# A change to a kernel

A Trainium2 kernel in raw Bass. Each change is traced through the code before it is run; then its result is given, and at the end why.

## The inputs

From the reference program:

~~~python
D_MODEL = 1024
BATCH = 1
SEQ = 256
DEPTH = 2
GRID_W = 64
CTX_LEN = 256
N_MIXERS = 4
Q_BLOCK = 128
CHUNK = 64
ROPE_THETA = 10000.0
NORM_EPS = 1e-6
N_MOD = 9
D_FF = 2816
DIFF_HEADS = 8
DIFF_HEAD_DIM = D_MODEL // DIFF_HEADS // 2
RET_HEADS = 4
RET_KEY_DIM = D_MODEL // RET_HEADS
RET_VAL_DIM = 2 * D_MODEL // RET_HEADS
HGRN_EXPAND = 128
HGRN_HEADS = D_MODEL // HGRN_EXPAND
HGRN_KEY_DIM = HGRN_EXPAND
HGRN_VAL_DIM = D_MODEL // HGRN_HEADS
GQA_HEAD_DIM = 128
GQA_Q_HEADS = D_MODEL // GQA_HEAD_DIM
GQA_KV_HEADS = 2
GQA_GROUP = GQA_Q_HEADS // GQA_KV_HEADS
kernel_name = "hybrid_interleaved_diffusion_trunk"
_drawn_inputs = setup_inputs
def setup_inputs(seed: int = 0) -> dict:
    key = jax.random.key(seed)
    ks = jax.random.split(key, 32)
    D, F = D_MODEL, D_FF
    cnt = [len(range(m, DEPTH, N_MIXERS)) for m in range(N_MIXERS)]
    nA, nB, nC, nD = cnt
    def nrm(i, shape, scale):
        return jax.random.normal(ks[i], shape, jnp.float32) * scale
    gqa_in = D + 2 * GQA_KV_HEADS * GQA_HEAD_DIM
    return {
        "x": nrm(0, (BATCH, SEQ, D), 1.0),
        "c": nrm(1, (BATCH, D), 1.0),
        "ctx": nrm(2, (BATCH, CTX_LEN, D), 1.0),
        "c_ctx": nrm(3, (D,), 1.0),
        "mod_w": nrm(4, (DEPTH, D, N_MOD * D), 0.5 * D ** -0.5),
        "mod_b": nrm(5, (DEPTH, N_MOD * D), 0.02),
        "ffn1_w13": nrm(6, (DEPTH, D, 2 * F), D ** -0.5),
        "ffn1_w2": nrm(7, (DEPTH, F, D), F ** -0.5),
        "ffn2_w13": nrm(8, (DEPTH, D, 2 * F), D ** -0.5),
        "ffn2_w2": nrm(9, (DEPTH, F, D), F ** -0.5),
        "diff_w_in": nrm(10, (nA, D, 3 * D), D ** -0.5),
        "diff_w_out": nrm(11, (nA, D, D), D ** -0.5),
        "diff_lambda": nrm(12, (nA, 4, DIFF_HEAD_DIM), 0.1),
        "diff_subln_g": 1.0 + nrm(13, (nA, 2 * DIFF_HEAD_DIM), 0.02),
        "ret_w_in": nrm(14, (nB, D, 6 * D), D ** -0.5),
        "ret_w_out": nrm(15, (nB, 2 * D, D), (2 * D) ** -0.5),
        "ret_decay_exp": 5.0 + jnp.arange(RET_HEADS, dtype=jnp.float32) + nrm(16, (nB, 2, RET_HEADS), 0.1),
        "hgrn_w_in": nrm(17, (nC, D, 5 * D), D ** -0.5),
        "hgrn_w_out": nrm(18, (nC, D, D), D ** -0.5),
        "hgrn_lb_logits": nrm(19, (DEPTH, D), 0.1),
        "hgrn_norm_g": 1.0 + nrm(20, (nC, HGRN_VAL_DIM), 0.02),
        "gqa_w_in": nrm(21, (nD, D, gqa_in), D ** -0.5),
        "gqa_w_out": nrm(22, (nD, D, D), D ** -0.5),
        "gqa_q_norm_g": 1.0 + nrm(23, (nD, GQA_HEAD_DIM), 0.02),
        "gqa_k_norm_g": 1.0 + nrm(24, (nD, GQA_HEAD_DIM), 0.02),
        "final_norm_g": 1.0 + nrm(25, (D,), 0.02),
    }
def setup_inputs(seed=0):
    import zlib
    import numpy as np
    out = dict(_drawn_inputs(seed))
    spreads = {}
    factors = {'diff_lambda': 3.766, 'diff_subln_g': 8.0, 'final_norm_g': 2.808}
    for name, (base, spread) in spreads.items():
        noise = np.random.default_rng([zlib.crc32(name.encode()), seed]).standard_normal(out[name].shape)
        drawn = base * np.exp(spread * noise) if base else spread * noise
        out[name] = __import__('jax').numpy.asarray(drawn.astype(out[name].dtype))
    for name, factor in factors.items():
        out[name] = (out[name] * factor).astype(out[name].dtype)
    return out
~~~

## The kernel

This version passes the check below. Parts that the changes do not touch are left out, as marked.

~~~python
from contextlib import ExitStack
import concourse.bass as bass
from concourse import mybir
import numpy as np
ALU = mybir.AluOpType
ACT = mybir.ActivationFunctionType
AX = mybir.AxisListType
F32 = mybir.dt.float32
F32R = mybir.dt.float32r
P = 128
D = 1024
DT = D // P
LAT = 256
CTX = 256
TOK = LAT + CTX
TT = TOK // P
F = 2816
FT = F // P
DEPTH = 2
N_MOD = 9
MODT = N_MOD * DT
EPS = 1e-6
GRID_W = 64
THETA = 10000.0
CW = 256
W2_ROWS = (6, 5, 6, 5)
UP_PAIRS = F // CW
DH = 8
DD = 64
LAM_INIT = 0.8 - 0.6 * float(np.exp(np.float64(0.0)))
# ... lines 31 to 40 stand in the diff
    t = np.arange(n_tokens, dtype=np.float32)
    row, col = np.floor(t / GRID_W).astype(np.float32), np.mod(t, GRID_W).astype(np.float32)
    inv = np.float32(THETA) ** (-np.arange(nq, dtype=np.float32) * np.float32(2.0) / np.float32(head_dim // 2))
    cos, sin = [], []
    for pos in (row, col):
# ... lines 46 to 60 left out
C_KEEP = 3 * P + LAT
C_DROPE = C_KEEP
C_RROPE = C_DROPE + 2 * LAT
# ... lines 64 to 83 stand in the diff
        else:
            add("ret_q", q=2, s=2)
            add("ret_k", q=2, s=2)
            add("ret_v", q=4, s=4)
            add("ret_attn")
            add("ret_gate", q=4, s=4, x=16)
# ... lines 90 to 98 stand in the diff
        return t[:, i, :]
    return t[:, bass.ds(i, 1), :].rearrange("p a b -> p (a b)")
def trunk(nc, x, c, ctx_in, c_ctx, mod_w, mod_b, f1_w13, f1_w2, f2_w13, f2_w2, diff_w_in, diff_w_out,
# ... lines 102 to 104 left out
    with ExitStack() as stack:
        def sb(name, shape, dt=F32, where=stack):
            return where.enter_context(nc.sbuf_tensor(name, shape, dt))
        def sem(name):
            return stack.enter_context(nc.semaphore(name))
        hT = sb("hT", [P, DT, TOK])
        xh = sb("xh", [P, DT, TOK], F32R)
# ... lines 112 to 115 left out
        tmp = sb("tmp", [P, 5, TOK])
        keep = sb("keep", [P, C_KEEP])
        ones = sb("ones", [P, P])
        modT = sb("modT", [P, DEPTH * MODT, 2])
        modb = sb("modb", [P, DEPTH * MODT])
        cond = sb("cond", [P, DT, 2])
        gcols = sb("gcols", [P, DT + 1])
        sc1 = sb("sc1", [P, DT, 2])
        gate = sb("gate", [P, DT, 2])
        small = sb("small", [P, 168])
# ... lines 126 to 133 stand in the diff
            uh = sb("uh", [P, FT, TOK], F32R, where=g)
            ul = sb("ul", [P, FT, TOK], F32R, where=g)
        with ExitStack() as g:
            oh = sb("oh", [P, 2 * D // P, LAT], F32R, where=g)
            ol = sb("ol", [P, 2 * D // P, LAT], F32R, where=g)
        region = sb("region", [P, 2 * FT * TOK])
        taken = [0]
        def part(*shape, at=None):
            a = taken[0] if at is None else at
            n = int(np.prod(shape))
            taken[0] = a + n
            assert taken[0] <= 2 * FT * TOK
            names = "abcd"[:len(shape)]
            flat = region[:, a:a + n]
            if len(shape) == 1:
                return flat
            return flat.rearrange(f"p ({' '.join(names)}) -> p {' '.join(names)}",
                                  **{k: v for k, v in zip(names[1:], shape[1:])})
        crows = part(P, at=0)
        brows = part(DEPTH, P)
# ... lines 154 to 163 stand in the diff
        ex = part(2, 2, TOK)
        aTd = part(2, TT, LAT)
        orawd = part(DH, TOK)
        droped = part(2, LAT)
        qr = part(DT, LAT, at=0)
        kr = part(DT, TOK)
        vr = part(TT, 2 * D)
        dec = part(2, TT, LAT)
# ... lines 172 to 187 left out
        pt = stack.enter_context(nc.psum_tensor("pt", [P, 8, TOK], F32))
        SUM, BC = 7, 6
# ... lines 190 to 193 left out
        first_tile_done = sem("first_tile_done")
        evac = [sem("evac0"), sem("evac1")]
        u_hi_done, u_ready = sem("u_hi_done"), sem("u_ready")
        x_ready = sem("x_ready")
        x_hi_done = sem("x_hi_done")
        normed, affine = sem("normed"), sem("affine")
        sq_ready, sq_added = sem("sq_ready"), sem("sq_added")
        sum_ready, var_ready, rstd_ready = sem("sum_ready"), sem("var_ready"), sem("rstd_ready")
# ... lines 202 to 209 stand in the diff
        lam_step, lam_exp = sem("lam_step"), sem("lam_exp")
        rope_landed, swapped, rope_terms, roped = (sem("rope_landed"), sem("swapped"), sem("rope_terms"),
                                                   sem("roped"))
        scored, topped, shifted, exped = sem("scored"), sem("topped"), sem("shifted"), sem("exped")
        share_step, mixed, probs_turned, probs_ready = (sem("share_step"), sem("mixed"), sem("probs_turned"),
                                                        sem("probs_ready"))
        pv_done, o_copied, o_squared, o_summed = sem("pv_done"), sem("o_copied"), sem("o_squared"), sem("o_summed")
        hvar_ready, hrstd_ready, hdiag_ready, hbcast_ready = (sem("hvar_ready"), sem("hrstd_ready"),
                                                              sem("hdiag_ready"), sem("hbcast_ready"))
        o_scaled, o_hi = sem("o_scaled"), sem("o_hi")
        g_step, g_act, expo_ready = sem("g_step"), sem("g_act"), sem("expo_ready")
        dec_sum, dec_exp, dec_done = sem("dec_sum"), sem("dec_exp"), sem("dec_done")
        rscored, rprobs, rpv, rcopied, rsquared, rsummed = (sem("rscored"), sem("rprobs"), sem("rpv"),
                                                            sem("rcopied"), sem("rsquared"), sem("rsummed"))
        rvar, rrstd, rdiag, rbcast, rscaled = sem("rvar"), sem("rrstd"), sem("rdiag"), sem("rbcast"), sem("rscaled")
        gated, gate_hi = sem("gated"), sem("gate_hi")
# ... lines 226 to 236 stand in the diff
            def load(n, slot, pair, src, rows=8, first=False):
                if not first:
                    sp.wait_ge(lo_ready, n - 1)
# ... lines 240 to 249 stand in the diff
            sp.dma_start(crows[3 * DT:3 * DT + 1, :], diff_subln_g).then_inc(rows_landed, 16)
            for L in range(DEPTH):
                sp.dma_start(brows[0:MODT, L, :], mod_b[L].rearrange("(m p) -> m p", p=P)).then_inc(rows_landed, 16)
            for n in range(2):
                sp.dma_start(xrows[:, n, :], x[0, n * P:(n + 1) * P, :]).then_inc(xrows_landed, 16)
# ... lines 255 to 262 stand in the diff
                    v = w13[ph["f"]][ph["L"]].rearrange("(k p) (a j c) -> a p k j c", p=P, a=2, c=CW)
                    def pair(i, first=False):
                        for s in range(2):
# ... lines 266 to 279 stand in the diff
                        "(k p) (j c) -> p k j c", p=P, c=CW)
                    nc_ = len(ph["rows"])
                    with sp.Fori(0, 2) as i:
                        for g in range(2):
                            k0 = 0
                            for e, rows in enumerate(ph["rows"]):
# ... lines 286 to 288 left out
                elif kind in ("diff_qk", "diff_v", "ret_q", "ret_k", "ret_v", "ret_gate"):
                    w, col0, count = {"diff_qk": (diff_w_in, 0, 4), "diff_v": (diff_w_in, 2 * D, 2),
# ... lines 291 to 299 left out
                    with sp.Fori(0, count) as i:
                        for s in range(2):
                            load(2 * (q0 + i) + s, s, None, column(v, 2 * i + s))
                elif kind == "final":
                    for n in range(2):
                        sp.wait_ge(y_copied, DT * (n + 1))
                        sp.dma_start(out[0, n * P:(n + 1) * P, :], yrows[:, n, :]).then_inc(stored, 16)
                    sp.wait_ge(stored, 32)
        @block.gpsimd
# ... lines 309 to 317 stand in the diff
            def power(n, T):
                pool.wait_ge(var_ready, n + 1)
                if n == 0:
# ... lines 321 to 323 left out
            clear(0)
            for d in range(DT):
                pool.wait_ge(sq_ready, d + 1)
                pool.wait_ge(sq_added, d + 1)
                add(d, d % 2, TOK)
            for ph in phases:
# ... lines 330 to 360 stand in the diff
                            pool.wait_ge(sq_added, 9 * n + 4 * i + b + 1)
                            add(None, b % 2, T)
                elif kind == "diff_attn":
                    pool.wait_ge(hvar_ready, 1)
                    nc.gpsimd.tensor_tensor(hrstd, hvar, nhalf.to_broadcast([P, DH * TT]), ALU.pow).then_inc(hrstd_ready, 1)
                elif kind == "ret_attn":
# ... lines 367 to 370 left out
        def _(act):
# ... lines 372 to 387 left out
            for d in range(DT):
                act.wait_ge(h_loaded, d + 1)
                if d >= 2:
                    act.wait_ge(sq_added, d)
                square(0, d, d % 2, d, TOK)
            for s in range(2):
                split(0, s, first=True)
            for ph in phases:
                kind, q0, s0, T = ph["kind"], ph["q"], ph["s"], ph.get("T")
# ... lines 397 to 403 stand in the diff
                            nc.scalar.activation(xh[:, k, b * LAT:(b + 1) * LAT], tmp[:, k % 2, b * LAT:(b + 1) * LAT],
                                                 ACT.Identity, bias=modT[:, m0 + k, b:b + 1],
                                                 scale=sc1[:, k, b:b + 1]).then_inc(x_hi_done, 1)
                elif kind == "up":
                    def pair(i):
                        for t in range(2):
                            tile_done(s0 + i, 0, t, 2 * (q0 + i))
                            nc.scalar.activation(tmp[:, t, 0:T], pt[:, t, 0:T], ACT.Silu).then_inc(evac[0], 1)
                        split(q0 + i + 1, 0)
                        for t in range(2):
                            act.wait_ge(evac[1], 2 * (s0 + i) + t + 1)
                            nc.scalar.copy(row(uh, 2 * i + t)[:, 0:T], tmp[:, 2 + t, 0:T]).then_inc(u_hi_done, 1)
                        split(q0 + i + 1, 1)
# ... lines 417 to 419 left out
                elif kind == "down":
                    nc_, n = len(ph["rows"]), ph["n"]
                    def two_tiles(i):
                        for g in range(2):
                            for e in range(nc_):
# ... lines 425 to 431 left out
                                pair = q0 + nc_ * i + c_ // 2 + 1
# ... lines 433 to 449 left out
                elif kind in ("diff_v", "ret_v"):
                    dst, count = (vd, 2) if kind == "diff_v" else (vr, 4)
# ... lines 452 to 493 left out
                elif kind == "ret_attn":
# ... lines 495 to 507 left out
                    for h in range(RH):
# ... lines 509 to 512 left out
                        for k in range(2):
                            nc.scalar.activation(dec[:, h % 2, 2 + k], gap, ACT.Exp, scale=lgam[:, h:h + 1],
                                                 bias=bias_f[:, 2 * h + k:2 * h + k + 1]).then_inc(dec_exp, 1)
                            nc.scalar.activation(tmp[:, 2 + h % 2, k * LAT:(k + 1) * LAT], gap, ACT.Exp,
                                                 scale=nlgam[:, RH + h:RH + h + 1],
                                                 bias=bias_b[:, 2 * h + k:2 * h + k + 1]).then_inc(dec_exp, 1)
# ... lines 519 to 535 left out
        def _(dve):
            def rest(chunk, s):
                dve.wait_ge(hi_ready, chunk + 1)
                nc.vector.tensor_tensor(wl[:, s], raw[:, s], wh[:, s].bitcast(F32), ALU.subtract).then_inc(lo_ready, 1)
            def tile_done(set_use, s, t, n):
                if t == 0:
# ... lines 542 to 557 stand in the diff
                                        ALU.mult).then_inc(cols_ready, 1)
            dve.wait_ge(turned, 2)
            nc.vector.tensor_copy(modb[:, 0:MODT], pt[:, 5, 0:MODT]).then_inc(unturned, 1)
            dve.wait_ge(turned, 3)
            nc.vector.tensor_copy(modb[:, MODT:2 * MODT], pt[:, 6, 0:MODT]).then_inc(unturned, 1)
            for d in range(DT):
                dve.wait_ge(turned, 4 + d)
                nc.vector.tensor_copy(hT[:, d, :], pt[:, d % 4, :]).then_inc(h_loaded, 1)
            dve.wait_ge(rows_landed, 16 * 8)
            nc.vector.tensor_tensor(lamp, lamr[:, 0:4:2, :], lamr[:, 1:4:2, :], ALU.mult).then_inc(lam_step, 1)
            dve.wait_ge(lam_step, 1)
# ... lines 569 to 576 stand in the diff
                kind, q0, s0, T = ph["kind"], ph["q"], ph["s"], ph.get("T")
                if kind in ("norm", "final"):
                    n, T = ph["n"], T or LAT
# ... lines 580 to 586 stand in the diff
                    dve.wait_ge(rstd_ready, n + 1)
                    for b in range(T // P):
                        nc.vector.tensor_scalar(diag[:, b * P:(b + 1) * P], ident, rstd[:, b:b + 1], None,
                                                ALU.mult).then_inc(diag_ready, 1)
# ... lines 591 to 602 left out
                    m0 = L * MODT + first * DT
# ... lines 604 to 609 left out
                    for k in range(DT):
# ... lines 611 to 613 left out
                        for b in range(halves):
                            cut = slice(b * LAT, (b + 1) * LAT)
                            nc.vector.tensor_scalar(tmp[:, 2 + k % 2, cut], tmp[:, k % 2, cut], sc1[:, k, b:b + 1],
                                                    modT[:, m0 + k, b:b + 1], ALU.mult, ALU.add).then_inc(affine, 1)
                        dve.wait_ge(affine, ph["xh"] + halves * (k + 1))
# ... lines 619 to 664 stand in the diff
                    def two_tiles(i):
                        for g in range(2):
                            for e in range(nc_):
                                c_ = g * nc_ + e
                                chunk = 2 * q0 + 2 * nc_ * i + c_
                                if e == nc_ - 1:
                                    for t in range(2):
                                        tile_done(s0 + i, g, t, chunk)
                                        d = 4 * i + 2 * g + t
                                        for b in range(T // LAT):
                                            cut = slice(b * LAT, (b + 1) * LAT)
                                            ins = nc.vector.scalar_tensor_tensor(
                                                row(hT, d)[:, cut], pt[:, 2 * g + t, cut], row(gate, d)[:, b:b + 1],
                                                row(hT, d)[:, cut], ALU.mult, ALU.add)
                                        ins.then_inc(evac[g], 1)
                                if isinstance(chunk, int) and chunk + 2 >= 2 * pairs_total:
                                    continue
                                rest(chunk + 2, c_ % 2)
                    if q0 + 2 * nc_ == pairs_total:
                        for i in range(2):
                            two_tiles(i)
# ... lines 686 to 693 stand in the diff
                    diff = kind == "diff_v"
                    per, count, base = (4, 2, 0) if diff else (2, 4, 16)
                    cos_sin = (lambda t: (droped[:, 0], droped[:, 1])) if diff else (lambda t: (rroped[:, 0, t % 2], rroped[:, 1, t % 2]))
                    def rope(r, bank, tile, table):
                        cos, sin = table
                        dve.wait_ge(swapped, r + 1)
                        nc.vector.tensor_tensor(tmp[:, bank % 2, 0:LAT], pt[:, bank, 0:LAT], sin, ALU.mult).then_inc(rope_terms, 1)
# ... lines 701 to 865 left out
        def _(pe):
            state = dict()
            def products(s, nk, hi, lo, T, start, stop, order, marks):
                def one(t, k):
                    a, b = start and k == 0, stop and k == nk - 1
                    cut = slice(t * P, (t + 1) * P)
                    bank = pt[:, s_bank + t, 0:T]
                    nc.tensor.matmul(bank, wh[:, s, k, cut], hi(k), start=a, stop=False)
                    nc.tensor.matmul(bank, wh[:, s, k, cut], lo(k), start=False, stop=False)
                    return nc.tensor.matmul(bank, wl[:, s, k, cut], hi(k), start=False, stop=b)
                s_bank = state["bank"]
                if order == "row":
                    for k in range(nk):
                        marks(k)
                        a = one(0, k)
                        b = one(1, k)
                else:
                    for k in range(nk):
                        a = one(0, k)
                    if stop:
                        a.then_inc(first_tile_done, 1)
                        marks(0)
                    for k in range(nk):
                        b = one(1, k)
                if stop and order == "row":
                    a.then_inc(first_tile_done, 1)
                b.then_inc(chunk_done, 1)
            def claim(s, set_use):
# ... lines 894 to 937 stand in the diff
            pe.wait_ge(keep_landed, 16)
            pe.wait_ge(rows_landed, 16 * 8)
            turn(pt[:, 4, 0:3 * DT + 1], crows[0:3 * DT + 1, :]).then_inc(turned, 1)
            for L in range(DEPTH):
                turn(pt[:, 5 + L, 0:MODT], brows[0:MODT, L, :]).then_inc(turned, 1)
            pe.wait_ge(xrows_landed, 16 * TT)
            for d in range(DT):
                if d >= 4:
                    pe.wait_ge(h_loaded, d - 3)
                for n in range(TT):
                    ins = turn(pt[:, d % 4, n * P:(n + 1) * P], xrows[:, n, d * P:(d + 1) * P])
# ... lines 949 to 957 stand in the diff
                if kind in ("norm", "final"):
                    n, T = ph["n"], T or LAT
                    pe.wait_ge(sq_added, 9 * (n + 1))
                    for b in range(T // P):
                        ins = nc.tensor.matmul(pt[:, SUM, b:b + 1], ssq[:, b * P:(b + 1) * P], ones[:, 0:1], start=True, stop=True)
                    ins.then_inc(sum_ready, 1)
                    pe.wait_ge(diag_ready, ph["dg"] + T // P)
                    nc.tensor.matmul(pt[:, BC, 0:T], ones[:], diag[:, 0:T], start=True, stop=True).then_inc(bcast_ready, 1)
                    if kind == "final":
                        for b in range(2):
                            for d in range(DT):
                                e = DT * b + d
                                pe.wait_ge(y_done, d + 1)
                                if e >= 4:
                                    pe.wait_ge(y_copied, e - 3)
# ... lines 973 to 992 stand in the diff
                    def natural_pair(i, first):
                        for s in range(2):
                            pe.wait_ge(lo_ready, 2 * (q0 + i) + s + 1)
                            claim(s, s0 + i)
                            for n in range(TT):
                                at = pt[:, 2 * s + n // 2, (n % 2) * CW:(n % 2 + 1) * CW]
                                cut = slice(n * P, (n + 1) * P)
                                for k in range(DT):
                                    nc.tensor.matmul(at, xh[:, k, cut], wh[:, s, k, :], start=(k == 0), stop=False)
                                    nc.tensor.matmul(at, xh[:, k, cut], wl[:, s, k, :], start=False, stop=False)
                                    ins = nc.tensor.matmul(at, xl[:, k, cut], wh[:, s, k, :], start=False, stop=(k == DT - 1))
# ... lines 1004 to 1018 left out
                elif kind == "diff_attn":
                    def score(u, b):
# ... lines 1021 to 1024 left out
                        for j in range(2):
                            half = slice(j * DD, (j + 1) * DD)
                            ins = nc.tensor.matmul(pt[:, 2 * b + j, 0:nk],
# ... lines 1028 to 1030 left out
                    def turn_probs(u, b):
# ... lines 1032 to 1035 left out
                        for k in range(k0, TT):
                            ins = turn(pt[:, 4 + b, k * P:(k + 1) * P], ex[:, b, 0, (k - k0) * P:(k - k0 + 1) * P])
                        ins.then_inc(probs_turned, 1)
                    def values(u):
# ... lines 1040 to 1044 left out
                        for k in range(k0, TT):
                            ins = nc.tensor.matmul(pt[:, 6, g * LAT:(g + 1) * LAT], vd[:, k, h * P:(h + 1) * P],
                                                   aTd[:, u % 2, k, :], start=(k == k0), stop=(k == TT - 1))
                        ins.then_inc(pv_done, 1)
                    def sum_head(h):
                        pe.wait_ge(o_squared, h + 1)
                        for b in range(TT):
                            ins = nc.tensor.matmul(pt[:, SUM, TT * h + b:TT * h + b + 1], tmp[:, h % 2, b * P:(b + 1) * P],
# ... lines 1053 to 1165 left out
~~~

## The check

Each version is built for the chip and then run in the instruction-level simulator with its race detector on. The run must end, and the outputs must be finite and agree with the reference within bounds. A version can fail by a data race, a semaphore race, a deadlock, NaN or inf, wrong values, a read of memory that it has not written, or a refusal by the build. The simulator fills memory that was never written with NaN and refuses most reads of bytes that still belong to an earlier tile.

## Change 1, to the kernel above

~~~diff
--- before.py
+++ after.py
@@ -31,10 +31,11 @@
 RH = 4
 RK = 256
 RV = 512
-EARLY_MODS = 28
-EARLY_NEED = 16
-STAGE = 8
-MODS_PER_PAIR = 4
+UNITS = DEPTH * MODT // 2
+START_UNITS = 2 * DT // 2
+START_ORDER = (1, 0, 3, 2, 5, 4, 7, 6)
+UNIT_STEPS = 2 * DT
+UP_UNITS = 2 * UP_PAIRS - 1
 G_STEPS = 18
 def rope_rows(n_tokens, head_dim):
     nq = head_dim // 4
@@ -64,20 +65,21 @@
 C_ALL = C_RROPE + 4 * LAT
 def plan():
     phases = []
-    at = dict(q=0, s=0, n=0, x=0, u=0, xh=0, dg=0)
+    at = dict(q=0, s=0, n=0, x=0, u=0, xh=0, dg=0, unit=START_UNITS)
     def add(kind, q=0, s=0, n=0, x=0, u=0, **kw):
         phases.append(dict(kind=kind, **at, **kw))
+        at["unit"] += kw.get("units", 0)
         halves = kw["T"] // LAT if kind == "norm" else 0
         for key, v in dict(q=q, s=s, n=n, x=x, u=u, xh=DT * halves, dg=2 * halves).items():
             at[key] += v
     for L in range(DEPTH):
         last = L == DEPTH - 1
         add("norm", n=1, x=DT, L=L, sub=0, T=TOK)
-        add("up", q=UP_PAIRS, s=UP_PAIRS, u=FT, L=L, f=1, T=TOK, mod0=L * MODT + EARLY_MODS, mods=UP_PAIRS)
+        add("up", q=UP_PAIRS, s=UP_PAIRS, u=FT, L=L, f=1, T=TOK, units=min(UP_UNITS, UNITS - at["unit"]))
         add("down", q=8, s=2, L=L, f=1, T=TOK, gate=2, half=0.5, rows=W2_ROWS)
         add("norm", n=1, x=DT, L=L, sub=1, T=TOK)
         if L == 0:
-            add("diff_qk", q=4, s=4)
+            add("diff_qk", q=4, s=4, units=3)
             add("diff_v", q=2, s=2)
             add("diff_attn", x=DH)
             add("down", q=2, s=2, L=L, f=0, T=TOK, gate=5, half=1.0, rows=(8,))
@@ -90,9 +92,10 @@
             add("down", q=4, s=2, L=L, f=0, T=LAT, gate=5, half=1.0, rows=(8, 8))
         add("norm", n=1, x=DT, L=L, sub=2, T=LAT if last else TOK)
         add("up", q=UP_PAIRS, s=UP_PAIRS, u=FT, L=L, f=2, T=LAT if last else TOK,
-            mod0=MODT if L == 0 else None, mods=EARLY_MODS // MODS_PER_PAIR if L == 0 else 0)
+            units=0 if last else UP_UNITS)
         add("down", q=8, s=2, L=L, f=2, T=LAT if last else TOK, gate=8, half=0.5, rows=W2_ROWS)
     add("final", n=1)
+    assert at["unit"] == UNITS
     return phases
 def row(t, i):
     if isinstance(i, int):
@@ -126,8 +129,9 @@
         ident, swap_d, swap_r, gap = keep[:, 0:P], keep[:, P:2 * P], keep[:, 2 * P:3 * P], keep[:, 3 * P:]
         ssq = tmp[:, 4, :]
         diag = tmp[:, 4, :]
+        acc = tmp[:, 4, :].rearrange("p (j c) -> p j c", j=2)
         modw = sb("modw", [P, 2 * DT * P])
-        modw_slot = modw[:].rearrange("p (s k c) -> p s k c", s=2, k=DT)
+        modw_slot = modw[:].rearrange("p (s k c) -> p s k c", s=2, k=DT // 2)
         later, earlier, twice = (modw[:, n * 2 * LAT:(n + 1) * 2 * LAT].rearrange("p (k t) -> p k t", k=2)
                                  for n in range(3))
         with ExitStack() as g:
@@ -154,10 +158,8 @@
         lamr = part(4, DD)
         lamp = part(2, DD)
         decr = part(2 * RH)
-        assert taken[0] <= 2 * TOK
-        in_uh = (FT * TOK - 2 * TOK) // (DT * CW)
-        stage = [part(DT, CW, at=2 * TOK + n * DT * CW if n < in_uh else FT * TOK + 2 * TOK + (n - in_uh) * DT * CW)
-                 for n in range(STAGE)]
+        stage = [part(DT, CW) for _ in range(START_UNITS)]
+        start_acc = [part(2, CW) for _ in range(2)]
         xrows = part(TT, D)
         qk = part(2 * DH, TOK, at=0)
         vd = part(TT, D)
@@ -202,8 +204,9 @@
         diag_ready, bcast_ready = sem("diag_ready"), sem("bcast_ready")
         cols_ready = sem("cols_ready")
         mod_landed = [sem("mod_landed0"), sem("mod_landed1")]
-        mod_used, mod_ready = sem("mod_used"), sem("mod_ready")
-        stage_landed = [sem(f"stage_landed{n}") for n in range(STAGE)]
+        unit_step = sem("unit_step")
+        unit_summed, unit_ready = sem("unit_summed"), sem("unit_ready")
+        stage_landed = [sem(f"stage_landed{n}") for n in range(START_UNITS)]
         keep_landed, xrows_landed, rows_landed = sem("keep_landed"), sem("xrows_landed"), sem("rows_landed")
         ones_ready, turned, unturned = sem("ones_ready"), sem("turned"), sem("unturned")
         cond_ready, h_loaded = sem("cond_ready"), sem("h_loaded")
@@ -226,11 +229,12 @@
         y_done, y_turned, y_copied, stored = sem("y_done"), sem("y_turned"), sem("y_copied"), sem("stored")
         w13 = {1: f1_w13, 2: f2_w13}
         w2 = {1: f1_w2, 2: f2_w2}
-        mod_v = [mod_w[L].rearrange("(k p) (m c) -> p k m c", p=P, c=P) for L in range(DEPTH)]
-        early_v = mod_w[0].rearrange("(k p) (m c) -> p k m c", p=P, c=CW)
-        early_groups = EARLY_MODS // 2
-        def mod_counts(L, group):
-            return L * MODT + (group + 1) * DT
+        unit_v = [mod_w[L].rearrange("(k p) (m c) -> p k m c", p=P, c=CW) for L in range(DEPTH)]
+        start_mine = START_UNITS // 2
+        def units_of(L, group):
+            return (L * MODT + (group + 1) * DT) // 2
+        def start_sum(position):
+            return pt[:, (4, 5, 0, 1, 2, 3)[position % 6], 0:4]
         block = stack.enter_context(nc.Block())
         @block.sync
         def _(sp):
@@ -240,10 +244,6 @@
                 sp.dma_start(raw[:, slot, 0:rows, :], src).then_inc(raw_landed[slot], 16)
             def column(v, j):
                 return v[:, :, j, :] if isinstance(j, int) else v[:, :, bass.ds(j, 1), :].rearrange("p k j c -> p k (j c)")
-            def early(g):
-                if g >= STAGE:
-                    sp.wait_ge(mod_used, 2 * (g - STAGE + 1))
-                sp.dma_start(stage[g % STAGE], early_v[:, :, g, :]).then_inc(stage_landed[g % STAGE], 16)
             sp.dma_start(keep[:], consts[:, 0:C_KEEP]).then_inc(keep_landed, 16)
             for k, src in enumerate((c, c_ctx.rearrange("(a n) -> a n", a=1), final_norm_g.rearrange("(a n) -> a n", a=1))):
                 sp.dma_start(crows[k * DT:(k + 1) * DT, :], src.rearrange("a (k p) -> (a k) p", p=P)).then_inc(rows_landed, 16)
@@ -255,8 +255,8 @@
                 sp.dma_start(xrows[:, 2 + n, :], ctx_in[0, n * P:(n + 1) * P, :]).then_inc(xrows_landed, 16)
             sp.dma_start(lamr, diff_lambda[0].partition_broadcast(P)).then_inc(rows_landed, 16)
             sp.dma_start(decr, ret_decay_exp[0].rearrange("r h -> (r h)").partition_broadcast(P)).then_inc(rows_landed, 16)
-            for g in range(STAGE):
-                early(g)
+            for g in range(START_UNITS):
+                sp.dma_start(stage[g], unit_v[0][:, :, g, :]).then_inc(stage_landed[g], 16)
             for ph in phases:
                 kind, q0 = ph["kind"], ph["q"]
                 if kind == "up":
@@ -266,14 +266,7 @@
                             load(2 * (q0 + i) + s, s, q0 + i, column(v[s], i), first=first)
                     if q0 == 0:
                         pair(0, first=True)
-                        for g in range(STAGE, early_groups):
-                            if g == (STAGE + early_groups) // 2:
-                                pair(1)
-                            early(g)
-                        rest = 2
-                    else:
-                        rest = 0
-                    with sp.Fori(rest, UP_PAIRS) as i:
+                    with sp.Fori(0 if q0 else 1, UP_PAIRS) as i:
                         pair(i)
                 elif kind == "down":
                     v = (w2[ph["f"]][ph["L"]] if ph["f"] else (diff_w_out if ph["L"] == 0 else ret_w_out)[0]).rearrange(
@@ -309,9 +302,10 @@
         def _(pool):
             nc.gpsimd.memset(ones[:], 1.0).then_inc(ones_ready, 1)
             nc.gpsimd.memset(nhalf, -0.5).then_inc(ones_ready, 1)
-            def clear(n):
+            def clear(n, units=0):
                 if n:
                     pool.wait_ge(bcast_ready, n)
+                    pool.wait_ge(unit_summed, units)
                 nc.gpsimd.memset(ssq, 0.0).then_inc(sq_added, 1)
             def add(count, slot, T):
                 nc.gpsimd.tensor_tensor(ssq[:, 0:T], ssq[:, 0:T], tmp[:, slot, 0:T], ALU.add).then_inc(sq_added, 1)
@@ -330,31 +324,27 @@
                 kind = ph["kind"]
                 if kind in ("norm", "final"):
                     power(ph["n"], ph.get("T", LAT))
-                elif kind == "up" and ph["mods"]:
-                    L, m0 = ph["mod0"] // MODT, ph["mod0"]
-                    early_left = ph["q"] == 0
-                    def fetch(m, slot):
-                        src = mod_v[L]
-                        j = m - L * MODT
+                if ph.get("units"):
+                    u0 = ph["unit"]
+                    def fetch(u, e, L):
+                        if not (isinstance(u, int) and u == START_UNITS):
+                            pool.wait_ge(unit_step, UNIT_STEPS * (u - 1 - start_mine) + UNIT_STEPS // 2 * (e + 1))
+                        j = u - L * MODT // 2
+                        src = unit_v[L][:, e * DT // 2:(e + 1) * DT // 2]
                         src = src[:, :, j, :] if isinstance(j, int) else src[:, :, bass.ds(j, 1), :].rearrange("p k m c -> p k (m c)")
-                        pool.dma_start(modw_slot[:, slot], src).then_inc(mod_landed[slot], 16)
-                    if early_left:
-                        fetch(m0, 0)
-                        fetch(m0 + 1, 1)
-                    else:
-                        for n in range(2):
-                            pool.wait_ge(mod_used, m0 + n - 1)
-                            fetch(m0 + n, n)
-                    for n in range(2, MODS_PER_PAIR):
-                        pool.wait_ge(mod_used, m0 + n - 1)
-                        fetch(m0 + n, n % 2)
-                    with pool.Fori(1, ph["mods"]) as i:
-                        for n in range(MODS_PER_PAIR):
-                            pool.wait_ge(mod_used, m0 + MODS_PER_PAIR * i + n - 1)
-                            fetch(m0 + MODS_PER_PAIR * i + n, n % 2)
-                elif kind == "down":
+                        pool.dma_start(modw_slot[:, e], src).then_inc(mod_landed[e], 16)
+                    for e in range(2):
+                        fetch(u0, e, u0 // (MODT // 2))
+                    for L in range(DEPTH):
+                        a = max(u0 + 1, L * MODT // 2)
+                        b = min(u0 + ph["units"], (L + 1) * MODT // 2)
+                        if a < b:
+                            with pool.Fori(a, b) as u:
+                                for e in range(2):
+                                    fetch(u, e, L)
+                if kind == "down":
                     n, T = ph["n"], ph["T"]
-                    clear(n)
+                    clear(n, ph["unit"])
                     with pool.Fori(0, 2) as i:
                         for b in range(4):
                             pool.wait_ge(sq_ready, DT * n + 4 * i + b + 1)
@@ -397,7 +387,7 @@
                 if kind == "norm":
                     n, x0, m0 = ph["n"], ph["x"], ph["L"] * MODT + 3 * ph["sub"] * DT
                     act.wait_ge(cols_ready, 2 * n + 1)
-                    act.wait_ge(mod_ready, mod_counts(ph["L"], 3 * ph["sub"] + 1))
+                    act.wait_ge(unit_ready, units_of(ph["L"], 3 * ph["sub"] + 1))
                     for k in range(DT):
                         act.wait_ge(normed, DT * n + k + 1)
                         for b in range(T // LAT):
@@ -542,16 +532,34 @@
                     dve.wait_ge(first_tile_done, 2 * set_use + s + 1)
                 else:
                     dve.wait_ge(chunk_done, n + 1)
-            def mod_out(m, b):
-                dve.wait_ge(mod_used, m + 1)
-                bias = modb[:, m:m + 1] if isinstance(m, int) else modb[:, bass.ds(m, 1)]
-                nc.vector.tensor_scalar(row(modT, m), pt[:, 4 + b, 0:2], bias, None, ALU.add).then_inc(mod_ready, 1)
+            def unit(u, at, w, landed):
+                for k in range(DT):
+                    if k % (DT // 2) == 0:
+                        dve.wait_ge(*landed(k // (DT // 2)))
+                    for j in range(2):
+                        if k:
+                            dve.wait_ge(unit_step, UNIT_STEPS * u + 2 * k + j - 1)
+                            nc.vector.scalar_tensor_tensor(at[:, j], w(k), cond[:, k, j:j + 1], at[:, j],
+                                                           ALU.mult, ALU.add).then_inc(unit_step, 1)
+                        else:
+                            nc.vector.tensor_scalar(at[:, j], w(k), cond[:, k, j:j + 1], None, ALU.mult).then_inc(unit_step, 1)
+            def unit_bias(u, position, at):
+                dve.wait_ge(unit_summed, position + 1)
+                two = slice(2 * u, 2 * u + 2) if isinstance(u, int) else bass.ds(2 * u, 2)
+                nc.vector.tensor_tensor(modT[:, two, :], at.rearrange("p (t j) -> p t j", t=2),
+                                        modb[:, two].rearrange("p (t j) -> p t j", j=1).broadcast_to([P, 2, 2]),
+                                        ALU.add).then_inc(unit_ready, 1)
+            def late_unit(u):
+                unit(u - start_mine, acc, lambda k: modw_slot[:, k // (DT // 2), k % (DT // 2), :],
+                     lambda e: (mod_landed[e], 16 * (u - START_UNITS + 1)))
+            def late_bias(u, odd):
+                unit_bias(u, u, pt[:, 4 + odd, 0:4])
             def mean(dst, src, width):
                 return nc.vector.tensor_scalar(dst, src, 1.0 / width, EPS, ALU.mult, ALU.add)
             def gate_columns(ph):
                 L, sub = ph["L"], ph["sub"]
                 m0 = L * MODT + (3 * sub + 2) * DT
-                dve.wait_ge(mod_ready, mod_counts(L, 3 * sub + 2))
+                dve.wait_ge(unit_ready, units_of(L, 3 * sub + 2))
                 if ph["n"]:
                     dve.wait_ge(normed, DT * ph["n"])
                 nc.vector.tensor_scalar(gate[:], modT[:, m0:m0 + DT, :], 1.0 if sub == 1 else 0.5, None,
@@ -569,8 +577,16 @@
             nc.vector.tensor_reduce(lam2, lamp, AX.X, ALU.add).then_inc(lam_step, 1)
             nc.vector.tensor_copy(lgam, decr).then_inc(g_step, 1)
             dve.wait_ge(unturned, 2)
-            for m in range(EARLY_NEED):
-                mod_out(m, m % 2)
+            dve.wait_ge(cond_ready, 3)
+            for w in range(start_mine):
+                if w >= 2:
+                    dve.wait_ge(unit_summed, 2 * (w - 2) + 2)
+                if w == start_mine - 1:
+                    for position in range(2):
+                        unit_bias(START_ORDER[position], position, start_sum(position))
+                unit(w, start_acc[w % 2], lambda k: stage[2 * w][:, k, :], lambda e: (stage_landed[2 * w], 16))
+            for position in range(2, START_UNITS):
+                unit_bias(START_ORDER[position], position, start_sum(position))
             for s in range(2):
                 rest(s, s)
             for ph in phases:
@@ -580,7 +596,7 @@
                     if kind == "norm":
                         L, first = ph["L"], 3 * ph["sub"]
                         m0 = L * MODT + (first + 1) * DT
-                        dve.wait_ge(mod_ready, mod_counts(L, first + 1))
+                        dve.wait_ge(unit_ready, units_of(L, first + 1))
                         nc.vector.tensor_scalar(sc1[:], modT[:, m0:m0 + DT, :], 1.0, None, ALU.add).then_inc(cols_ready, 1)
                     dve.wait_ge(sum_ready, n + 1)
                     mean(var[:, 0:T // P], pt[:, SUM, 0:T // P], D).then_inc(var_ready, 1)
@@ -619,46 +635,42 @@
                         dve.wait_ge(x_hi_done, ph["xh"] + halves * (k + 1))
                         nc.vector.tensor_tensor(xl[:, k, 0:T], tmp[:, 2 + k % 2, 0:T], xh[:, k, 0:T].bitcast(F32),
                                                 ALU.subtract).then_inc(x_ready, 1)
-                    if not (n == 0):
+                    if units_of(L, first + 2) <= ph["unit"]:
                         gate_columns(ph)
                 elif kind == "up":
-                    def pair(i, mods, first=False):
-                        m = None if not mods else ph["mod0"] + MODS_PER_PAIR * i
-                        behind = first or not mods
-                        if not behind:
-                            mod_out(m, 0)
+                    u0 = ph["unit"]
+                    def pair(i, units):
+                        if units:
+                            late_bias(u0 + 2 * i - 2, u0 % 2)
+                            late_unit(u0 + 2 * i - 1)
                         rest(2 * (q0 + i + 1), 0)
-                        if not behind:
-                            mod_out(m + 1, 1)
+                        if units:
+                            late_bias(u0 + 2 * i - 1, (u0 + 1) % 2)
+                            late_unit(u0 + 2 * i)
                         for t in range(2):
                             tile_done(s0 + i, 1, t, 2 * (q0 + i) + 1)
                             dve.wait_ge(evac[0], 2 * (s0 + i) + t + 1)
                             nc.vector.tensor_tensor(tmp[:, 2 + t, 0:T], tmp[:, t, 0:T], pt[:, 2 + t, 0:T],
                                                     ALU.mult).then_inc(evac[1], 1)
-                            if not behind and t == 0:
-                                mod_out(m + 2, 0)
                         for t in range(2):
                             dve.wait_ge(u_hi_done, ph["u"] + 2 * i + t + 1)
                             nc.vector.tensor_tensor(row(ul, 2 * i + t)[:, 0:T], tmp[:, 2 + t, 0:T],
                                                     row(uh, 2 * i + t)[:, 0:T].bitcast(F32), ALU.subtract).then_inc(u_ready, 1)
                         rest(2 * (q0 + i + 1) + 1, 1)
-                        if not behind:
-                            mod_out(m + 3, 1)
-                        if first and q0 == 0:
-                            for e in range(EARLY_NEED, EARLY_MODS):
-                                mod_out(e, e % 2)
-                        if first and mods:
-                            for e in range(MODS_PER_PAIR):
-                                mod_out(m + e, e % 2)
-                    pair(0, ph["mods"] > 0, first=True)
-                    if ph["mods"]:
-                        with dve.Fori(1, ph["mods"]) as i:
+                    pair(0, False)
+                    if ph["units"]:
+                        late_unit(u0)
+                    beside = 1 + ph["units"] // 2
+                    if beside > 1:
+                        with dve.Fori(1, beside) as i:
                             pair(i, True)
-                    if ph["mods"] < UP_PAIRS:
-                        with dve.Fori(max(1, ph["mods"]), UP_PAIRS) as i:
+                        late_bias(u0 + ph["units"] - 1, u0 % 2)
+                    if beside < UP_PAIRS:
+                        with dve.Fori(beside, UP_PAIRS) as i:
                             pair(i, False)
-                    if ph["n"] == 1:
-                        gate_columns(dict(L=0, sub=0, n=0))
+                    sub = 0 if ph["f"] == 1 else 2
+                    if units_of(ph["L"], 3 * sub + 2) > u0:
+                        gate_columns(dict(L=ph["L"], sub=sub, n=ph["n"] - 1))
                 elif kind == "down":
                     nc_ = len(ph["rows"])
                     dve.wait_ge(cols_ready, 2 * ph["n"])
@@ -686,8 +698,16 @@
                     else:
                         with dve.Fori(0, 2) as i:
                             two_tiles(i)
-                elif kind in ("diff_qk", "ret_q", "ret_k"):
-                    with dve.Fori(0, (2 if kind != "diff_qk" else 4)) as i:
+                elif kind == "diff_qk":
+                    for i in range(4):
+                        rest(2 * (q0 + i + 1), 0)
+                        if i < ph["units"]:
+                            late_unit(ph["unit"] + i)
+                        rest(2 * (q0 + i + 1) + 1, 1)
+                        if i < ph["units"]:
+                            late_bias(ph["unit"] + i, (ph["unit"] + i) % 2)
+                elif kind in ("ret_q", "ret_k"):
+                    with dve.Fori(0, 2) as i:
                         for s in range(2):
                             rest(2 * (q0 + i + 1) + s, s)
                 elif kind in ("diff_v", "ret_v"):
@@ -894,44 +914,35 @@
                 if not (isinstance(set_use, int) and set_use == 0):
                     pe.wait_ge(evac[s], 2 * set_use)
                 state["bank"] = 2 * s
-            def mod_tile(m, w, b):
-                if not (isinstance(m, int) and m < 2):
-                    pe.wait_ge(mod_ready, m - 1)
-                for k in range(DT):
-                    ins = nc.tensor.matmul(pt[:, 4 + b, 0:2], w(k), cond[:, k, :], start=(k == 0), stop=(k == DT - 1))
-                ins.then_inc(mod_used, 1)
-            def early_mod(m):
-                g = m // 2
-                pe.wait_ge(stage_landed[g % STAGE], 16 * (g // STAGE + 1))
-                mod_tile(m, lambda k: stage[g % STAGE][:, k, (m % 2) * P:(m % 2 + 1) * P], m % 2)
+            def start_unit(position, u):
+                pe.wait_ge(stage_landed[u], 16)
+                for t in range(2):
+                    for k in range(DT):
+                        ins = nc.tensor.matmul(start_sum(position)[:, 2 * t:2 * t + 2], stage[u][:, k, t * P:(t + 1) * P],
+                                               cond[:, k, :], start=(k == 0), stop=(k == DT - 1))
+                ins.then_inc(unit_summed, 1)
+            def sum_unit(w, at, out_):
+                pe.wait_ge(unit_step, UNIT_STEPS * (w + 1))
+                for t in range(2):
+                    for j in range(2):
+                        ins = nc.tensor.matmul(out_[:, 2 * t + j:2 * t + j + 1], at[:, j, t * P:(t + 1) * P], ones[:, 0:1],
+                                               start=True, stop=True)
+                ins.then_inc(unit_summed, 1)
+            def sum_late(u, odd):
+                pe.wait_ge(unit_ready, u - 1)
+                sum_unit(u - start_mine, acc, pt[:, 4 + odd, 0:4])
             def x_tiles(T):
                 return (lambda k: xh[:, k, 0:T]), (lambda k: xl[:, k, 0:T])
-            def linear_pair(ph, i, T, first, x0, mods):
+            def linear_pair(ph, i, T, first, x0, units=()):
                 hi, lo = x_tiles(T)
-                m0 = None if not mods else ph["mod0"] + MODS_PER_PAIR * i
                 for s in range(2):
                     pe.wait_ge(lo_ready, 2 * (ph["q"] + i) + s + 1)
                     claim(s, ph["s"] + i)
                     if first:
                         products(s, DT, hi, lo, T, True, True, "row", lambda k: pe.wait_ge(x_ready, x0 + k + 1) if s == 0 else None)
                     else:
-                        def between(_, s=s):
-                            if mods:
-                                late_mod_at(ph, i, 2 * s)
-                        products(s, DT, hi, lo, T, True, True, "tile", between)
-                        if mods:
-                            late_mod_at(ph, i, 2 * s + 1)
-                if first and ph["q"] == 0:
-                    for m in range(EARLY_NEED, EARLY_MODS):
-                        early_mod(m)
-                if first and mods:
-                    for e in range(MODS_PER_PAIR):
-                        late_mod_at(ph, i, e)
-            def late_mod_at(ph, i, e):
-                m = ph["mod0"] + MODS_PER_PAIR * i + e
-                slot = e % 2
-                pe.wait_ge(mod_landed[slot], 16 * ((ph["mod0"] - EARLY_MODS) // 2 + 2 * i + e // 2 + 1))
-                mod_tile(m, lambda k: modw_slot[:, slot, k, :], slot)
+                        products(s, DT, hi, lo, T, True, True, "tile",
+                                 lambda _: sum_late(*units[s]) if s < len(units) else None)
             def turn(dst, src):
                 n = src.shape[0]
                 return nc.tensor.transpose(dst, src, ident[0:n, 0:n])
@@ -949,9 +960,15 @@
                 ins.then_inc(turned, 1)
             pe.wait_ge(cond_ready, 3)
             pe.wait_ge(unturned, 2)
-            for m in range(EARLY_NEED):
-                early_mod(m)
             pe.wait_ge(ones_ready, 1)
+            pe.wait_ge(h_loaded, DT)
+            for position, u in enumerate(START_ORDER):
+                if position >= 6:
+                    pe.wait_ge(unit_ready, position - 5)
+                if u % 2:
+                    start_unit(position, u)
+                else:
+                    sum_unit(u // 2, start_acc[u // 2 % 2], start_sum(position))
             pe.wait_ge(h_loaded, DT)
             for ph in phases:
                 kind, q0, s0, T = ph["kind"], ph["q"], ph["s"], ph.get("T")
@@ -973,20 +990,29 @@
                                 turn(pt[:, e % 4, 0:P], ylast[:, d, b * P:(b + 1) * P]).then_inc(y_turned, 1)
                 elif kind == "up":
                     x0 = ph["x"] - DT
-                    linear_pair(ph, 0, T, True, x0, ph["mods"] > 0)
-                    if ph["mods"]:
-                        with pe.Fori(1, ph["mods"]) as i:
-                            linear_pair(ph, i, T, False, x0, True)
-                    if ph["mods"] < UP_PAIRS:
-                        with pe.Fori(max(1, ph["mods"]), UP_PAIRS) as i:
-                            linear_pair(ph, i, T, False, x0, False)
+                    u0 = ph["unit"]
+                    linear_pair(ph, 0, T, True, x0)
+                    beside = 1 + ph["units"] // 2
+                    if beside > 1:
+                        with pe.Fori(1, beside) as i:
+                            linear_pair(ph, i, T, False, x0, [(u0 + 2 * i - 2, u0 % 2), (u0 + 2 * i - 1, (u0 + 1) % 2)])
+                        sum_late(u0 + ph["units"] - 1, u0 % 2)
+                    if beside < UP_PAIRS:
+                        with pe.Fori(beside, UP_PAIRS) as i:
+                            linear_pair(ph, i, T, False, x0)
                 elif kind in ("diff_qk", "ret_q", "ret_k", "ret_gate"):
                     count, T = {"diff_qk": (4, TOK), "ret_q": (2, LAT), "ret_k": (2, TOK), "ret_gate": (4, LAT)}[kind]
                     fresh = kind in ("diff_qk", "ret_q")
                     if fresh:
-                        linear_pair(ph, 0, T, True, ph["x"] - DT, False)
-                    with pe.Fori(1 if fresh else 0, count) as i:
-                        linear_pair(ph, i, T, False, None, False)
+                        linear_pair(ph, 0, T, True, ph["x"] - DT)
+                    if kind == "diff_qk":
+                        for i in range(1, count):
+                            u = ph["unit"] + i - 1
+                            linear_pair(ph, i, T, False, None, [(u, u % 2)])
+                        pe.wait_ge(unit_ready, ph["unit"] + ph["units"])
+                    else:
+                        with pe.Fori(1 if fresh else 0, count) as i:
+                            linear_pair(ph, i, T, False, None)
                 elif kind in ("diff_v", "ret_v"):
                     diff = kind == "diff_v"
                     per, count, base = (4, 2, 0) if diff else (2, 4, 16)
~~~

### Trace

1. The diff, hunk by hunk.
 - Constants: 8 start units, each 256 columns of `mod_w`; `UNIT_STEPS` 16, `UP_UNITS` 21.
 - `plan`: a running `unit`, with `units` on up and diff_qk.
 - SBUF: `acc` aliases `tmp[:, 4]` (also `ssq`, `diag`); `modw_slot` becomes [2, 4, 256]; `stage` and `start_acc` are laid in `region`.
 - Semaphores: `unit_step`, `unit_summed`, `unit_ready` replace `mod_used`, `mod_ready`.
 - Sync: eight stage loads, then weight pair 0 and, in the first up, the loop over pairs from 1.
 - Pool: `clear` gains a wait, and `fetch` loads half units.
 - Scalar: one wait renamed.
 - Vector: `unit`, `unit_bias`, the start loop, up and diff_qk interleaving, gate timing.
 - Tensor: `start_unit`, `sum_unit`, `sum_late`, called inside `products`; PSUM banks 0 to 5.

2. Plan counts. UNITS = 2*72/2 = 72. Units: 8, up +21 = 29, diff_qk +3 = 32, up +21 = 53, up of L=1 `min(21, 19)` = 72, last up 0. The assert holds. `beside` is 11, 11, 10 and 1. With 21 units, pairs 1..10 handle two each, from u0+1 to u0+20, and `late_unit(u0)` precedes them. With 19, pairs 1..9 reach u0+18. The closing `late_bias(u0 + ph["units"] - 1, u0 % 2)` has the right parity, since the count is odd.

3. Region space. 128 + 256 + 256 + 128 + 8 = 776 words; stage 8*2048 = 16384; `start_acc` 1024; `xrows` 4096. The sum is 22280, against 2*22*512 = 22528. It fits. `modw` holds 2*4*256 = 2048 words, its full size.

4. Could `uh`/`ul` overwrite stage or `start_acc` while read? Their first writes come in the first up, after norm 0. There Scalar waits `unit_ready` for `units_of(0, 1)` = 16/2 = 8, and Vector increments it only after each `unit_summed`, so all start sums are finished. Tensor's start reads and Vector's stage reads both lie behind that count. Closed.

5. Startup chain. `START_ORDER` alternates Tensor units 1, 3, 5, 7 with Vector units 0, 2, 4, 6. Position 1 waits `unit_step` 16, position 3 waits 32, position 5 waits 48, position 7 waits 64. Vector w=2 reuses `start_acc[0]` after `unit_summed` 2, which is position 1 (unit 0). At w=3 it waits 4, which is position 3 (unit 2). Does position 6 deadlock? It waits `unit_ready` 1, and Vector issues biases 0 and 1 before `unit(3)`, needing the sums up to 4, all before position 6. Position 7 waits 2, already issued as well. No cycle.

6. Startup banks: positions use 4, 5, 0, 1, 2, 3, 4, 5. Bank 4 held the turned rows and 5 the turned bias; `cond_ready` 3 and `unturned` 2 stand before. Banks 0..3 held the x transposes, and `pe.wait_ge(h_loaded, DT)` precedes the loop. The first up claims banks 0 and 2 without an evac wait. Tensor has by then waited `diag_ready` from Vector, issued after all the biases had completed their place in Vector's FIFO, and `unit_ready` 8 gates that norm on Vector too. Closed.

7. Accumulation flags. In `start_unit`, t=1 starts in the same bank after t=0 has finished. The Trainium skill (PSUM page) says `first_mm` clears bits and not data, so columns 0:2 survive. `sum_unit` issues four single start/stop matmuls, which add nothing later. Output column 2t+j agrees with `"p (t j) -> p t j", t=2` and with modT's [unit tile, condition].

8. Vector accumulation. Step (k, j) waits 16u + 2k + j - 1. The earlier step on the same half, (k-1, j), has number 2(k-1)+j+1 = 2k+j-1. For k=1, j=0 that is 1; for k=7, j=1 it is 14. So the same-engine read-after-write always has its semaphore, one of the cures that the Trainium skill (VectorE page) names. `cond` is covered by the new `dve.wait_ge(cond_ready, 3)`, and each half's data by `landed`.

9. Fetches. Unit 8 needs no slot wait. Unit 9, e=0 waits 16*4+8 = 72: unit 8 has index 4 and starts at 64, so its first four k are read. With e=1 it waits 80. Unit 29 waits 392 and 400. Vector's landing wait is 16*(u-7): 16 for unit 8, 32 for unit 9. Only one DMA per slot semaphore can be in flight. From u0=32 the loops are 33..36 on L=0 and 36..53 on L=1; from 53 only 54..72 with L=1. The source index u-36L stays in 0..35.

10. Late banks and waits. Unit 8 uses bank 4, last used at position 6; `pe.wait_ge(unit_ready, u - 1)` gives 7, exactly that bias. Unit 9 waits 8 for bank 5. Middle: u0=8, i=5 gives sums 16 (bank 4) and 17 (bank 5), waiting 15 and 16. Last: unit 28, bank 4, waiting 27. u0=29 gives bank 5 and u0=53 bank 5; the parity agrees on both engines.

11. Does interleaving lock in an up pair? Tensor's s=0 sum of u0+2i-2 needs `late_unit` issued in pair i-1 (or before the loop), before Vector's tile waits. Vector's first bias of pair i needs only that sum. It then makes u0+2i-1 and performs the slot 0 `rest`, whose Scalar split needs Tensor's chunk s=0, already past its sum. Tensor's s=1 first tile needs `lo_ready` 2(q0+i)+2 and evac[1], both from pair i-1. Vector's second bias then clears. `sum_late` after the loop waits only on the unit from the last pair. No cycle.

12. diff_qk. Vector i=0: rest, unit 29, rest, bias 29. Tensor sums 29 in pair 1 at s=0, which needs the first rest only. Units 30 and 31 follow in pairs 2 and 3. Tensor then waits `unit_ready` 32 before diff_v and attention can take banks 4 and 5. The Scalar evacuation in that phase is left out.

13. Is `acc` safe against `ssq` and `diag`? The next down's Pool `clear(n, ph["unit"])` waits `unit_summed` 29, 32, 53 or 72, so Tensor has read the last `acc`. Vector writes the first `acc` after norm; Tensor's read of `diag` ends at `bcast_ready`, and Vector's consumption of it stands in left-out lines 591 to 602. The printed `x_hi_done` wait also depends on `normed` values, which need the broadcast. Between units, `late_bias` waits for Tensor's sum before the overwrite.

14. Gates. Norm 0: 12 <= 8 is false, so the up computes it (12 > 8) with n=0. Norm sub 1: 24 <= 29, at once. Norm sub 2: scale needs 32 and has 32; gate needs 36, deferred to the up (36 > 32) with n=2. L=1 sub 0 needs 48 against 53, at once, and the up skips; the later ones need at most 72. Each gate comes exactly once, and down's `cols_ready` 2n is met: 2 for the first, 6 for the third.

15. Operands. Bias has one PSUM input [P,2,2] and one SBUF broadcast; output is fp32 SBUF. `broadcast_to` is a method not used in the printed lines, though `to_broadcast` and `partition_broadcast` are; this remains a small build risk. Another is any left-out caller of `linear_pair` or use of `mod_used`; the unchanged lines cannot be judged.

16. Weighing. No fault found in counts, banks or ordering. The riskiest new access is `acc` over `ssq`/`diag`, closed by `pool.wait_ge(unit_summed, units)` and by `dve.wait_ge(unit_summed, position + 1)`. The forecast is a pass.

Verdict before the run: it passes the check (chance of passing: 82 in 100).

### Result

The version passed the check.

## Why change 1 passed

A near version failed with a data race:

~~~text
PsumBankConflict: PSUM bank conflict (core 0): DVE READ(pt) and the earlier PE WRITE(pt) both use PSUM bank 4, partitions 0-31, and nothing orders them: the earlier instruction is PE instruction #101 and engine DVE is only synchronized with PE instructions through #75.
Prior Instruction I-6686 :  PE Matmult out=[dt.float32@pt_set+2060:[[4096, 128], [1, 2]]] in=[dt.float32@cond_set+10:[[16, 128], [1, 2]], dt.float32@region_set+16392:[[22528, 128], [1, 128]]] start_tensor_calc=False stop_tensor_calc=False tile_size=(128, 128) tile_position=(0, 0) 
[cut]
~~~

From that version to this one (the hunks that bear on the fault; 4 others are left out):

~~~diff
--- before.py
+++ after.py
@@ -235,5 +235,5 @@
             return (L * MODT + (group + 1) * DT) // 2
         def start_sum(position):
-            return pt[:, 4 + position % 2, 4 * (position // 2):4 * (position // 2) + 4]
+            return pt[:, (4, 5, 0, 1, 2, 3)[position % 6], 0:4]
         block = stack.enter_context(nc.Block())
         @block.sync
@@ -581,7 +582,10 @@
                 if w >= 2:
                     dve.wait_ge(unit_summed, 2 * (w - 2) + 2)
+                if w == start_mine - 1:
+                    for position in range(2):
+                        unit_bias(START_ORDER[position], position, start_sum(position))
                 unit(w, start_acc[w % 2], lambda k: stage[2 * w][:, k, :], lambda e: (stage_landed[2 * w], 16))
-            for position, u in enumerate(START_ORDER):
-                unit_bias(u, position, start_sum(position))
+            for position in range(2, START_UNITS):
+                unit_bias(START_ORDER[position], position, start_sum(position))
             for s in range(2):
                 rest(s, s)
@@ -957,5 +962,8 @@
             pe.wait_ge(unturned, 2)
             pe.wait_ge(ones_ready, 1)
+            pe.wait_ge(h_loaded, DT)
             for position, u in enumerate(START_ORDER):
+                if position >= 6:
+                    pe.wait_ge(unit_ready, position - 5)
                 if u % 2:
                     start_unit(position, u)
~~~

The weak place is the start sums: Tensor writes `start_sum(position)` while Vector reads earlier sums in `unit_bias`.

In the near version every even position used bank 4. The message's output offset 2060 is 4*512 + 12, so position 6; `cond_set+10` and region 16392 = 776 + 7*2048 + 5*256 give unit 7, k = 5. Recounted, 35 transposes plus 16 + 4 + 16 + 4 matmuls end at #75, the fourth `unit_summed`. That is Vector's wait before `unit(3)`; #101 is the sixth matmul of position 6. A start bias waits only for its own position, so it could read bank 4 during that write. Disjoint columns do not help.

Here `(4, 5, 0, 1, 2, 3)[position % 6]` gives positions 0 to 5 separate banks. Positions 6 and 7 return to banks 4 and 5 behind `pe.wait_ge(unit_ready, position - 5)`, values 1 and 2. Vector issues biases 0 and 1 before `unit(3)`, so that wait can be met early. `pe.wait_ge(h_loaded, DT)`, now before the loop, frees banks 0 to 3 from the transposed input.

The rule, that two engines may not touch one bank and quadrant unordered, is in the message and the Trainium skill (PSUM page).

On a chip. No chip run of this version is shown, and a pass in the simulator leaves that open.

The trace in hindsight. The forecast was right. Steps 5 and 6 decide it: the bank list, `unit_ready` 1 and 2, and `h_loaded`. Step 5 treats the position 6 wait only as a possible deadlock, and step 6 tests Vector's bias reads against the first up's writes to banks 0 to 3, but not against Tensor's later start sums in banks 4 and 5, which is the fault of the near version; step 10 does test it for the late units. Step 16 ranks `acc` as the riskiest access instead. The pass settles the build doubt over `broadcast_to` in step 15. Step 13 leans partly on left-out lines, as does the Scalar evacuation in step 12, and both say so.

To carry over. When small partial sums move into shared PSUM banks, check for each bank that the reader's last access is ordered before the next matmul there, whatever the columns, and that the reader issues that access before anything waiting on the later sum.
